# A change to a kernel

A Trainium2 kernel in Tile. Each change is traced through the code before it is run; then its result is given, and at the end why.

## The inputs

From the reference program:

~~~python
D_MODEL = 1024
BATCH = 1
SEQ = 256
DEPTH = 1
GRID_W = 64
CTX_LEN = 256
N_HEADS = 8
HEAD_DIM = 64
ATT_W = N_HEADS * HEAD_DIM
WIN_H = 8
WIN_W = 16
POOL_WINDOWS = (2, 4, 8, 16)
POOL_GROUPS = 4
POOL_DIM = 128
POOL_W = POOL_GROUPS * POOL_DIM
PROJ_W = 3 * ATT_W + POOL_W + 2 * D_MODEL
SPLIT_POINTS = (ATT_W, 2 * ATT_W, 3 * ATT_W, 3 * ATT_W + POOL_W, 3 * ATT_W + POOL_W + D_MODEL)
N_GROUPS = 4
EXPERTS_PER_GROUP = 8
N_EXPERTS = N_GROUPS * EXPERTS_PER_GROUP
TOP_K_EXPERT = 2
D_EXPERT = 512
N_MOD = 6
DEEPNORM_ALPHA = (2.0 * DEPTH) ** 0.25
DEEPNORM_BETA = (8.0 * DEPTH) ** -0.25
LN_EPS = 1e-5
NEG_INF = -1e30
kernel_name = "hybrid_natten_pool_hmoe_dit"
~~~

The reference program's inputs, by name, type and shape:

~~~text
x: float32 [1, 256, 1024]
c: float32 [1, 1024]
ctx: float32 [1, 256, 1024]
c_ctx: float32 [1024]
ln_in_g: float32 [1024]
ln_in_b: float32 [1024]
w_mod: float32 [1, 1024, 6144]
b_mod: float32 [1, 6144]
w_in: float32 [1, 1024, 4096]
rpb: float32 [1, 8, 15, 31]
w_pool_grp: float32 [1, 4, 128, 128]
pool_scale: float32 [1, 512]
w_attn_proj: float32 [1, 512, 1024]
w_pool_proj: float32 [1, 512, 1024]
w_out: float32 [1, 1024, 1024]
ln1_g: float32 [1, 1024]
ln1_b: float32 [1, 1024]
w_router_group: float32 [1, 1024, 4]
b_router_group: float32 [1, 4]
w_router_expert: float32 [1, 1024, 32]
b_router_expert: float32 [1, 32]
w_expert_gate: float32 [1, 32, 1024, 512]
w_expert_up: float32 [1, 32, 1024, 512]
w_expert_down: float32 [1, 32, 512, 1024]
ln2_g: float32 [1, 1024]
ln2_b: float32 [1, 1024]
~~~

## The kernel

This version passes the check below.

~~~python
from contextlib import ExitStack
import concourse.bass as bass
import concourse.tile as tile
from concourse import mybir
from concourse.bass import ds
from concourse._compat import with_exitstack
F32 = mybir.dt.float32
F32R = mybir.dt.float32r
BF = mybir.dt.bfloat16
I32 = mybir.dt.int32
AF = mybir.ActivationFunctionType
OP = mybir.AluOpType
AX = mybir.AxisListType
PSUM = bass.MemoryType.PSUM
D = 1024
KD = 8
T = 256
H = 8
NE = 32
FE = 512
CAP = 32
EG = 4
OV = 23
ALPHA = 2.0 ** 0.25
EPS = 1e-5
NEG = -1e30
WINS = (2, 4, 8, 16)
PIECES = ((0, 256, 512, 768, 1024), (0, 256, 512, 768, 1024))
@with_exitstack
def block_kernel(ctx, tc, x, cx, cols, rows, gate_bias, bands, w_mod, w_in, bias, w_grp, w_attn, w_pool, w_out,
                 w_rg, w_re, b_r, w_gate, w_up, w_down, out):
    nc = tc.nc
    P = 128
    keep = ctx.enter_context(tc.tile_pool(name="keep", bufs=1))
    longs = ExitStack()
    N = longs.enter_context(tc.tile_pool(name="N", bufs=1))
    ring = ctx.enter_context(tc.tile_pool(name="ring", bufs=8, side="right"))
    ps = ctx.enter_context(tc.tile_pool(name="ps", bufs=1, space=PSUM))
    V = nc.vector
    def acc(name):
        return ps.tile([P, 512], F32, tag="acc", bufs=4, name=name)
    def two(name):
        return ps.tile([P, 512], F32, tag="two", bufs=2, name=name)
    def tmpb(name):
        return ps.tile([P, 512], F32, tag="tmp", bufs=2, name=name)
    def big(shape, name):
        return ring.tile(shape, F32, tag="big", name=name)
    early, first = [True], [True]
    def fp(ins):
        return tc.keep_in_program_order(ins) if first[0] else ins
    def fx(ins):
        return tc.keep_in_program_order(ins) if early[0] else ins
    def split(hi, lo, src, low=None):
        fx(nc.scalar.copy(hi, src))
        fx((low or V).tensor_sub(lo, src, hi.bitcast(F32)))
    def mm3(o, ws, i0, ms, j0, start, stop):
        for n, (a, b) in enumerate(((0, 0), (0, 1), (1, 0))):
            fp(nc.tensor.matmul(o, lhsT=ws[a][i0], rhs=ms[b][j0], start=start and n == 0, stop=stop and n == 2,
                                skip_group_check=True))
    def flat(t):
        return t.rearrange("p a b -> p (a b)")
    ALL = slice(None)
    colt = keep.tile([P, 84], F32, name="colt")
    nc.sync.dma_start(colt, cols)
    G_IN, B_IN, B_SH, B_SC, C_LAT, C_CTX, L1G, L1B, B_SH2, B_SC2, P_SC = range(0, 88, 8)
    ident = keep.tile([P, P], F32, name="ident")
    nc.gpsimd.memset(ident, 1.0)
    nc.gpsimd.affine_select(ident, ident, pattern=[[1, P]], compare_op=OP.is_equal, fill=0.0, base=0,
                            channel_multiplier=-1)
    epst = keep.tile([P, 1], F32, name="epst")
    nc.gpsimd.memset(epst, EPS)
    selc = N.tile([P, 2], F32, name="selc")
    nc.gpsimd.tensor_add(selc, ident[:, 0:2], ident[:, 32:34])
    nc.gpsimd.tensor_add(selc, selc, ident[:, 64:66])
    nc.gpsimd.tensor_add(selc, selc, ident[:, 96:98])
    ones = N.tile([P, P], F32, name="ones")
    nc.gpsimd.memset(ones, 1.0)
    onesb = N.tile([P, P], BF, name="onesb")
    nc.gpsimd.memset(onesb, 1.0)
    before = N.tile([P, P], BF, name="before")
    nc.gpsimd.affine_select(before, onesb, pattern=[[1, P]], compare_op=OP.is_gt, fill=0.0, base=0,
                            channel_multiplier=-1)
    iota = keep.tile([P, CAP], F32, name="iota")
    nc.gpsimd.iota(iota, pattern=[[1, CAP]], base=1, channel_multiplier=0, allow_small_or_imprecise_dtypes=True)
    zeros = N.tile([P, 256], F32, name="zeros")
    nc.gpsimd.memset(zeros, 0.0)
    rev = N.tile([P, NE], F32, name="rev")
    nc.gpsimd.iota(rev, pattern=[[-1, NE]], base=NE, channel_multiplier=0, allow_small_or_imprecise_dtypes=True)
    hrow = [N.tile([P, D], F32, name=f"hrow{i}") for i in range(2)]
    g2b = keep.tile([P, D], F32, name="g2b")
    gbt = g2b[:, 0:512]
    sil = N.tile([P, KD, 32], F32, name="sil")
    kv = N.tile([P, 8, 512], F32, tag="k16", name="kv")
    kT, vr = kv[:, 0:4, :], kv[:, 4:8, :]
    xbs = ExitStack()
    XB = xbs.enter_context(tc.tile_pool(name="XB", bufs=2))
    wss = ExitStack()
    W = wss.enter_context(tc.tile_pool(name="W", bufs=4))
    xas = ExitStack()
    XA = xas.enter_context(tc.tile_pool(name="XA", bufs=2))
    gts = ExitStack()
    G = gts.enter_context(tc.tile_pool(name="G", bufs=1))
    atts = ExitStack()
    Q = atts.enter_context(tc.tile_pool(name="Q", bufs=1))
    S1 = atts.enter_context(tc.tile_pool(name="S1", bufs=2))
    ctxs = ExitStack()
    C = ctxs.enter_context(tc.tile_pool(name="C", bufs=2))
    def x4(X, name, dt=F32):
        return X.tile([P, D], dt, tag="x4", bufs=2, name=name)
    def moments(src, name):
        st = keep.tile([P, 2, 6], F32, tag="st", bufs=2, name=name + "st")
        for i in range(2):
            V.bn_stats(st[:, i, :], src[i])
        mv = keep.tile([P, 4], F32, tag="mv", bufs=4, name=name + "mv")
        V.bn_aggr(mv[:, 0:2], flat(st))
        nc.scalar.activation(mv[:, 2:3], mv[:, 1:2], AF.Sqrt, bias=epst, scale=1.0)
        V.reciprocal(mv[:, 3:4], mv[:, 2:3])
        return mv
    def halves(t):
        return [t[:, 512 * j:512 * j + 512] for j in range(2)]
    V.memset(sil, 0.0)
    for j, c0 in enumerate((C_LAT, C_CTX)):
        with tc.high_priority():
            nc.scalar.activation(sil[:, :, j], colt[:, c0:c0 + 8], AF.Silu)
    mu4 = N.tile([P, 4], F32, name="mu4")
    with tc.high_priority():
        nc.scalar.activation(mu4[:, 0:1], epst, AF.Sqrt)
    w_in_k = w_in.rearrange("(k p) f -> p k f", p=P)
    w_mod_k = w_mod.rearrange("(k p) f -> p k f", p=P)
    wqs, wms = {}, {}
    def load_mod(k):
        wms[k] = big([P, KD, 2, P], f"wm{k}")
        for s in range(2):
            nc.sync.dma_start(wms[k][:, :, s, :], w_mod_k[:, :, D * s + P * k:D * s + P * k + P])
    def load_qk(k):
        if k % 2 == 0:
            wqs[k] = wqs[k + 1] = big([P, 2, D], f"wq{k}")
        nc.sync.dma_start(wqs[k][:, k % 2, :], w_in_k[:, k, 0:D])
    xn = []
    def load_x(i):
        t = x4((XA, XB)[i // 2], f"xn{i}")
        nc.sync.dma_start(t, (x if i < 2 else cx)[P * (i % 2):P * (i % 2) + P, :])
        xn.append(t)
    for i in range(2):
        load_x(i)
    load_mod(0)
    load_qk(0)
    for i in range(2, 4):
        load_x(i)
    def spread(i):
        st = keep.tile([P, 2, 6], F32, tag="st", bufs=2, name=f"x{i}st")
        for j, t in enumerate(halves(xn[i])):
            fx(V.bn_stats(st[:, j, :], t))
        mv = keep.tile([P, 4], F32, tag="mv", bufs=4, name=f"x{i}mv")
        fx(V.bn_aggr(mv[:, 0:2], flat(st)))
        fx(nc.scalar.activation(mv[:, 2:3], mv[:, 1:2], AF.Sqrt, bias=epst, scale=1.0))
        return mv
    def normalise(i, mv):
        fx(V.reciprocal(mv[:, 3:4], mv[:, 2:3]))
        if i % 2:
            fx(V.tensor_scalar(xn[i], xn[i], mv[:, 0:1], mv[:, 3:4], op0=OP.subtract, op1=OP.mult))
        else:
            fx(V.scalar_tensor_tensor(mv[:, 2:3], mv[:, 0:1], -1.0, mv[:, 3:4], op0=OP.mult, op1=OP.mult))
            fx(nc.scalar.activation(xn[i], xn[i], AF.Identity, bias=mv[:, 2:3], scale=mv[:, 3:4]))
    def wsplit(src, name, low=None):
        hi = W.tile([P, 512], F32R, tag="whi", name=name + "h")
        lo = W.tile([P, 512], F32R, tag="wlo", name=name + "l")
        split(hi, lo, src, low)
        return hi, lo
    hL = G.tile([P, 2, KD, 256], F32R, name="hL")
    hC = C.tile([P, 2, KD, 256], F32R, bufs=1, name="hC")
    hTs = [(t[:, 0], t[:, 1]) for t in (hL, hC)]
    qa = [two(f"qa{i}") for i in range(2)]
    ka = [acc(f"ka{i}") for i in range(4)]
    bst = Q.tile([P, H, 6, 64], F32, name="bst")
    qT = Q.tile([P, 4, 256], F32, name="qT")
    def modulation(k):
        if k > 1:
            load_mod(k)
            load_qk(k)
        wm = wms[k]
        pm = tmpb(f"pm{k}")
        for j in range(KD):
            g = j % 4
            fp(nc.tensor.matmul(pm[32 * g:32 * g + 32, 0:256], lhsT=sil[:, j, :], rhs=wm[:, j], start=j < 4,
                                stop=j >= 4))
        pms = C.tile([P, 2, P], F32, tag="pms", name=f"pms{k}")
        fx(V.tensor_copy(flat(pms), pm[:, 0:256]))
        return pm, pms
    def modulation_columns(k, pm, pms):
        for s in range(2):
            tc.keep_in_program_order(nc.tensor.matmul(pm[:, 256 + 2 * s:258 + 2 * s], lhsT=pms[:, s, :], rhs=selc, start=True, stop=True))
        mc = C.tile([P, 2, 2], F32, tag="mc", name=f"mc{k}")
        fx(V.tensor_scalar(mc[:, 0], pm[:, 256:258], colt[:, B_SH + k:B_SH + k + 1], None, op0=OP.add))
        fx(V.tensor_scalar(mc[:, 1], pm[:, 258:260], colt[:, B_SC + k:B_SC + k + 1], 1.0, op0=OP.add, op1=OP.add))
        sc = C.tile([P, 2, 2], F32, tag="sc", name=f"sc{k}")
        fx(V.scalar_tensor_tensor(sc[:, 0], mc[:, 1], colt[:, B_IN + k:B_IN + k + 1], mc[:, 0], op0=OP.mult,
                               op1=OP.add))
        fx(V.tensor_scalar(sc[:, 1], mc[:, 1], colt[:, G_IN + k:G_IN + k + 1], None, op0=OP.mult))
        return sc
    def turn_x(k, js):
        pt = tmpb(f"pt{k}{js[0]}")
        for i in range(2 * js[0], 2 * js[-1] + 2):
            fp(nc.tensor.transpose(pt[:, P * i:P * i + P], xn[i][:, P * k:P * k + P], ident))
        return pt
    def modulate(k, sc, js, pt=None):
        pt = pt or turn_x(k, js)
        hm = C.tile([P, 512], F32, tag="hm", name=f"hm{k}{js[0]}")
        for j in js:
            hs = slice(256 * j, 256 * j + 256)
            fx(V.tensor_scalar(hm[:, hs], pt[:, hs], sc[:, 1, j:j + 1], sc[:, 0, j:j + 1], op0=OP.mult, op1=OP.add))
            split(hTs[j][0][:, k, :], hTs[j][1][:, k, :], hm[:, hs])
    def queries(k, ws):
        for m in range(4):
            mm3(qa[m // 2][:, 256 * (m % 2):256 * (m % 2) + 256], ws, (ALL, slice(P * m, P * m + P)),
                hTs[0], (ALL, k), k == 0 and m % 2 == 0, k == 7)
    def keys(k, ws, js=(0, 1)):
        for m in range(4):
            for j in js:
                mm3(ka[m][:, 256 * j:256 * j + 256], ws, (ALL, slice(P * m, P * m + P)), hTs[j], (ALL, k),
                    k == 0 and j == 0, k == 7)
    t = tmpb("warm0")
    for _ in range(12):
        tc.keep_in_program_order(nc.tensor.matmul(t[:, 0:256], lhsT=ones, rhs=zeros, start=True, stop=True))
    mv0 = spread(0)
    normalise(0, mv0)
    mv1 = spread(1)
    normalise(1, mv1)
    pt0 = turn_x(0, (0,))
    p0 = modulation(0)
    w0 = wqs[0][:, 0, :].rearrange("p (a b) -> p a b", a=2)
    ws0 = [[W.tile([P, 512], F32R, tag=t, name=f"w0{t}{a}") for t in ("whi", "wlo")] for a in range(2)]
    for a in range(2):
        fx(nc.scalar.copy(ws0[a][0], w0[:, a]))
    sc0 = modulation_columns(0, *p0)
    modulate(0, sc0, (0,), pt0)
    for a in range(2):
        fx(V.tensor_sub(ws0[a][1], w0[:, a], ws0[a][0].bitcast(F32)))
    queries(0, ws0[0])
    keys(0, ws0[1], (0,))
    mv2 = spread(2)
    mv3 = spread(3)
    normalise(2, mv2)
    normalise(3, mv3)
    modulate(0, sc0, (1,))
    keys(0, ws0[1], (1,))
    load_mod(1)
    load_qk(1)
    def splits(k):
        return [wsplit(wqs[k][:, k % 2, 512 * a:512 * a + 512], f"w{k}{a}") for a in range(2)]
    ws = splits(1)
    for k in range(KD):
        if k + 1 < KD:
            p = modulation(k + 1)
            pt = turn_x(k + 1, (0, 1))
        first[0] = False
        if k:
            queries(k, ws[0])
        old = ws
        if k + 1 < KD:
            modulate(k + 1, modulation_columns(k + 1, *p), (0, 1), pt)
            if k:
                ws = splits(k + 1)
        if k:
            keys(k, old[1])
        early[0] = k < 2
    for i in range(2):
        nc.scalar.activation(flat(qT[:, 2 * i:2 * i + 2, :]), qa[i], AF.Copy, scale=0.125)
    for m in range(4):
        V.tensor_copy(kT[:, m, :], ka[m])
    nc.sync.dma_start(bst, bias)
    gin, bin_ = (N.tile([P, D], F32, tag=f"bc{i}", name=f"gb{i}") for i in range(2))
    for i, t in enumerate((gin, bin_)):
        nc.sync.dma_start(t, rows[:, D * i:D * i + D].to_broadcast([P, D]))
    for i in range(2):
        V.tensor_mul(hrow[i], xn[i], gin)
        V.tensor_add(hrow[i], hrow[i], bin_)
    G2c = keep.tile([P, KD], F32, name="G2c")
    B2c = keep.tile([P, KD], F32, name="B2c")
    shc = N.tile([P, KD], F32, name="shc")
    scc = N.tile([P, KD], F32, name="scc")
    for j in range(4):
        nc.sync.dma_start(gbt[32 * j:32 * j + 1], gate_bias[j:j + 1])
    sums = []
    def mod_load(n, a):
        w = big([P, 4, 512], f"wr{n}{a}")
        nc.sync.dma_start(w, w_mod_k[:, 4 * a:4 * a + 4, 2048 + 512 * n:2560 + 512 * n])
        return w
    def mod_sum(n):
        pm = tmpb(f"pr{n}")
        for a in range(2):
            w = mod_load(n, a)
            for j in range(4):
                nc.tensor.matmul(pm[32 * j:32 * j + 32], lhsT=sil[:, 4 * a + j, :], rhs=w[:, j, :], start=a == 0,
                                 stop=a == 1, skip_group_check=True)
        ms = N.tile([P, 512], F32, tag="ms", bufs=2, name=f"ms{n}")
        nc.scalar.copy(ms.rearrange("q (b p) -> q p b", b=4), pm.rearrange("q (p b) -> q p b", b=4))
        sums.append((n, ms, True))
    part = {}
    def mod_half(n, a):
        if a == 0:
            part[n] = N.tile([P, 512], F32, tag="ms", bufs=2, name=f"ms{n}")
        ms, w, k = part[n], mod_load(n, a), 4 * a
        o = ms if n // 2 in (0, 3) else ms.rearrange("q (b p) -> q p b", b=4)
        for j in range(4):
            v = w[:, j, :] if n // 2 in (0, 3) else w[:, j, :].rearrange("q (p b) -> q p b", b=4)
            if k + j == 0:
                V.tensor_scalar(o, v, sil[:, 0, 0:1], None, op0=OP.mult)
            else:
                V.scalar_tensor_tensor(o, v, sil[:, k + j, 0:1], o, op0=OP.mult, op1=OP.add)
        if a == 0:
            return
        if n // 2 in (0, 3):
            r = 32 * (n % 2 + n // 6 * 2)
            V.tensor_add(ms[r:r + 1], ms[r:r + 1], gbt[r:r + 1])
        sums.append((n, ms, False))
    def mod_use():
        if not sums or sums[0][0] >= 6:
            return
        n, ms, quad = sums.pop(0)
        pb = tmpb(f"pb{n}")
        if n < 2:
            nc.tensor.matmul(pb, lhsT=ones, rhs=ms, start=True, stop=True)
            nc.scalar.copy(g1b[:, 512 * n:512 * n + 512], pb)
            return
        c = slice(4 * (n % 2), 4 * (n % 2) + 4)
        for b in range(4):
            nc.tensor.matmul(pb[:, b:b + 1], lhsT=ms[:, P * b:P * b + P], rhs=selc[:, 0:1] if quad else ones[:, 0:1],
                             start=True, stop=True)
        def cc(base):
            return colt[:, base + c.start:base + c.stop]
        if n < 4:
            V.tensor_add(shc[:, c], pb[:, 0:4], cc(B_SH2))
        else:
            V.tensor_add(scc[:, c], pb[:, 0:4], cc(B_SC2))
            V.scalar_tensor_tensor(G2c[:, c], scc[:, c], 1.0, cc(L1G), op0=OP.add, op1=OP.mult)
            V.scalar_tensor_tensor(B2c[:, c], scc[:, c], 1.0, cc(L1B), op0=OP.add, op1=OP.mult)
            V.tensor_add(B2c[:, c], B2c[:, c], shc[:, c])
    def scores(m):
        tt, c = m // 4, m % 4
        ss = [(two if m < 2 else acc)(f"s{m}{r}") for r in range(2)]
        for r in range(2):
            hr = slice(64 * r, 64 * r + 64)
            ins = nc.tensor.matmul(ss[r], lhsT=qT[hr, c, P * tt:P * tt + P], rhs=kT[hr, c, :], start=True, stop=True)
            if r or m > 1:
                tc.keep_in_program_order(ins)
        for r in range(2):
            soft(2 * m + r, ss[r])
    def soft(n, s):
        tt, h = n // 8, n % 8
        sb = S1.tile([P, 512], F32, tag="sb", bufs=4, name=f"sb{n}")
        mx = S1.tile([P, 8], F32, tag="mx", bufs=6, name=f"mx{n}")
        V.tensor_tensor_reduce(sb[:, 0:256], s[:, 0:256], flat(bst[:, h, 2 - 2 * tt:6 - 2 * tt, :]), 1.0,
                               -3.0e38, OP.add, OP.max, mx[:, 0:1])
        V.tensor_tensor_reduce(sb[:, 256:512], s[:, 256:512], zeros, 1.0, mx[:, 0:1], OP.add, OP.max, mx[:, 1:2])
        V.tensor_scalar(mx[:, 2:3], mx[:, 1:2], -1.0, None, op0=OP.mult)
        nc.scalar.activation(sb, sb, AF.Exp, bias=mx[:, 2:3], scale=1.0, accum_out=mx[:, 3:4])
        V.reciprocal(mx[:, 4:5], mx[:, 3:4])
        V.tensor_scalar(sb, sb, mx[:, 4:5], None, op0=OP.mult)
        sbs[n] = sb
    def turn_p(n):
        sb = sbs.pop(n)
        pt = tmpb(f"ptt{n}")
        for j in range(4):
            nc.tensor.transpose(pt[:, P * j:P * j + P], sb[:, P * j:P * j + P], ident)
        t = S.tile([P, 4, P], F32, tag="pT", bufs=4, name=f"pT{n}")
        nc.scalar.copy(flat(t), pt)
        pTs[n] = t
    sbs = {}
    for m in range(2):
        scores(m)
    g1b = N.tile([P, D], F32, tag="bc0", name="g1b")
    va = [acc(f"va{i}") for i in range(4)]
    for k in range(KD):
        if k % 4 == 0:
            wv = big([P, 4, 512], f"wv{k}")
            nc.sync.dma_start(wv, w_in_k[:, k:k + 4, 1024:1536])
        mod_use()
        if k in (1, 2, 4, 5):
            mod_half(k // 3, k % 3 - 1)
        ws = wsplit(wv[:, k % 4, :], f"wvs{k}")
        for i in range(4):
            mm3(va[i], hTs[i // 2], (ALL, k, slice(P * (i % 2), P * (i % 2) + P)), ws, (ALL, ALL), k == 0, k == 7)
    mod_use()
    for i in range(4):
        nc.scalar.copy(vr[:, i, :], va[i])
    ctxs.close()
    scrs = ExitStack()
    S = scrs.enter_context(tc.tile_pool(name="S", bufs=2))
    yaT = [x4(XA, f"yaT{i}", F32R).rearrange("p (k t) -> p k t", k=4) for i in range(2)]
    pTs = {}
    for i in range(1, 16, 2):
        turn_p(i - 1)
        turn_p(i)
        tt, m = i // 8, i % 8 // 2
        ts = slice(P * tt, P * tt + P)
        if m == 0:
            mod_use()
        if m == 1:
            mod_sum(2 + tt)
        if i < 12:
            scores(i // 2 + 2)
        po = tmpb(f"po{tt}{m}")
        for j in range(4):
            for r in range(2):
                ins = nc.tensor.matmul(po[64 * r:64 * r + 64, 0:P],
                                 lhsT=vr[:, j, 128 * m + 64 * r:128 * m + 64 * r + 64], rhs=pTs[i - 1 + r][:, j, :],
                                 start=j == 0, stop=j == 3)
                if i < 12 and j + r == 0:
                    tc.keep_in_program_order(ins)
        split(yaT[0][:, m, ts], yaT[1][:, m, ts], po[:, 0:P])
    scrs.close()
    atts.close()
    B = gts.enter_context(tc.tile_pool(name="B", bufs=1))
    ring2 = ctx.enter_context(tc.tile_pool(name="ring2", bufs=4, side="right"))
    wpa = N.tile([P, 4, D], F32, tag="k16", name="wpa")
    band = big([P, 4, 2, 256], "band")
    nc.sync.dma_start(band, bands)
    ur = B.tile([P, 2, 512], F32, name="ur")
    ua = [two(f"ua{i}") for i in range(2)]
    for k in range(KD):
        if k % 4 == 0:
            wu = big([P, 4, 512], f"wu{k}")
            nc.sync.dma_start(wu, w_in_k[:, k:k + 4, 1536:2048])
        mod_use()
        ws = wsplit(wu[:, k % 4, :], f"wus{k}")
        for i in range(2):
            mm3(ua[i], hTs[0], (ALL, k, slice(P * i, P * i + P)), ws, (ALL, ALL), k == 0, k == 7)
    for i in range(2):
        nc.scalar.copy(ur[:, i, :], ua[i])
    wgt = B.tile([P, 4, P], F32, name="wgt")
    nc.sync.dma_start(wgt, w_grp.rearrange("g i o -> i g o"))
    ypT = [x4(XB, f"ypT{i}", F32R).rearrange("p (k t) -> p k t", k=4) for i in range(2)]
    for g in range(4):
        pp = tmpb(f"pp{g}")
        for i, t0, t1 in ((0, 0, 136), (1, 136, 256), (1, 120, 136)):
            nc.tensor.matmul(pp[:, t0:t1], lhsT=ur[:, i, P * g:P * g + P], rhs=band[:, g, i, t0:t1],
                             start=i == 0, stop=i == 1, skip_group_check=True)
        pd = B.tile([P, 256], F32, tag="pd", bufs=2, name=f"pd{g}")
        nc.scalar.copy(pd, pp[:, 0:256])
        pq = tmpb(f"pq{g}")
        nc.tensor.matmul(pq[:, 0:256], lhsT=wgt[:, g, :], rhs=pd, start=True, stop=True)
        py = B.tile([P, 256], F32, tag="pd", bufs=2, name=f"py{g}")
        nc.scalar.activation(py, pq[:, 0:256], AF.Copy, scale=colt[:, P_SC + g:P_SC + g + 1])
        split(ypT[0][:, g, :], ypT[1][:, g, :], py)
    sg = [ring2.tile([P, KD, 256], F32, tag="big2", name=f"sg{b}") for b in range(2)]
    for b in range(2):
        ga = [acc(f"ga{b}{i}") for i in range(4)]
        for k in range(KD):
            if k % 2 == 0:
                wg = big([P, 2, D], f"wg{b}{k}")
                nc.sync.dma_start(wg, w_in_k[:, k:k + 2, 2048 + D * b:2048 + D * b + D])
            for j in range(2):
                ws = wsplit(wg[:, k % 2, 512 * j:512 * j + 512], f"wgs{b}{k}{j}", V)
                for m in range(4):
                    mm3(ga[2 * j + m // 2][:, 256 * (m % 2):256 * (m % 2) + 256], ws,
                        (ALL, slice(P * m, P * m + P)), hTs[0], (ALL, k), k == 0 and m % 2 == 0, k == 7)
            mod_use()
            if k in (1, 2, 4, 5):
                mod_half(4 + 2 * b + k // 3, k % 3 - 1)
        for i in range(4):
            nc.scalar.activation(flat(sg[b][:, 2 * i:2 * i + 2, :]), ga[i], AF.Sigmoid)
    gts.close()
    ring3 = ctx.enter_context(tc.tile_pool(name="ring3", bufs=3, side="right"))
    for b, w in enumerate((w_attn, w_pool)):
        wk = w.rearrange("(k p) f -> p k f", p=P)
        pj = [acc(f"pj{b}{i}") for i in range(4)]
        for k in range(4):
            if k % 2 == 0:
                wp = big([P, 2, D], f"wp{b}{k}") if b else wpa[:, k:k + 2, :]
                nc.sync.dma_start(wp, wk[:, k:k + 2, :])
            for j in range(2):
                ws = wsplit(wp[:, k % 2, 512 * j:512 * j + 512], f"wps{b}{k}{j}")
                for m in range(4):
                    mm3(pj[2 * j + m // 2][:, 256 * (m % 2):256 * (m % 2) + 256], ws,
                        (ALL, slice(P * m, P * m + P)), (yaT, ypT)[b], (ALL, k),
                        k == 0 and m % 2 == 0, k == 3)
            mod_use()
        if b == 0:
            xas.close()
            ring5 = ctx.enter_context(tc.tile_pool(name="ring5", bufs=1, side="right"))
        if b == 1:
            mT = N.tile([P, 2, KD, 256], F32R, tag="k16", name="mT")
        lows = []
        for i in range(4):
            s = flat(sg[b][:, 2 * i:2 * i + 2, :])
            if b == 0:
                V.tensor_mul(s, pj[i], s)
                continue
            tc.keep_in_program_order(V.tensor_mul(s, pj[i], s))
            o = flat(sg[0][:, 2 * i:2 * i + 2, :])
            tc.keep_in_program_order(V.tensor_add(o, o, s))
            hi, lo = (flat(mT[:, n, 2 * i:2 * i + 2, :]) for n in range(2))
            tc.keep_in_program_order(nc.scalar.copy(hi, o))
            lows.append((lo, o, hi))
            if i == 1:
                lo, o, hi = lows.pop(0)
                tc.keep_in_program_order(V.tensor_sub(lo, o, hi.bitcast(F32)))
        if lows:
            lo, o, hi = lows.pop(0)
            V.tensor_sub(lo, o, hi.bitcast(F32))
    rw = N.tile([P, D], F32, tag="bc1", name="rw")
    wr, GW, BW = (rw[:, 288 * i:288 * i + 288].rearrange("p (k e) -> p k e", k=KD) for i in range(3))
    wr4 = wr.rearrange("p (a b) e -> p a b e", a=2)
    for w, e in ((w_rg, slice(0, 4)), (w_re, slice(4, 36))):
        for a in range(2):
            nc.sync.dma_start(wr4[:, a, :, e], w.rearrange("(a p b) e -> a p b e", a=2, b=4)[a])
    V.tensor_mul(GW, wr, G2c.unsqueeze(2).to_broadcast([P, KD, 36]))
    V.tensor_mul(BW, wr, B2c.unsqueeze(2).to_broadcast([P, KD, 36]))
    gb = N.tile([P, 72], F32, name="gb")
    for i, t in enumerate((GW, BW)):
        V.tensor_reduce(gb[:, 36 * i:36 * i + 36], t.rearrange("p k e -> p e k"), axis=AX.X, op=OP.add)
    brow = N.tile([1, 36], F32, name="brow")
    nc.sync.dma_start(brow, b_r)
    V.tensor_add(gb[0:1, 36:72], gb[0:1, 36:72], brow)
    pgb = tmpb("pgb")[:, 0:72]
    nc.tensor.matmul(pgb, lhsT=ones, rhs=gb, start=True, stop=True)
    gbs = N.tile([P, 72], F32, name="gbs")
    V.tensor_copy(gbs, pgb)
    w_out_k = w_out.rearrange("(k p) f -> p k f", p=P)
    pls = [two(f"pl{i}") for i in range(2)]
    rT = [x4(XB, f"rT{j}").rearrange("p (k t) -> p k t", k=4) for j in range(2)]
    mT2 = (mT[:, 0], mT[:, 1])
    rst = [N.tile([P, 2, 6], F32, name=f"rst{i}") for i in range(2)]
    def logits(j, i):
        for k in range(4):
            nc.tensor.matmul(pls[i][:, 0:36], lhsT=rT[j][:, k, P * i:P * i + P], rhs=GW[:, 4 * j + k, :],
                             start=j == 0 and k == 0, stop=j == 1 and k == 3)
    for j in range(2):
        cs = slice(512 * j, 512 * j + 512)
        oa = [acc(f"oa{i}{j}") for i in range(2)]
        todo = []
        for k in range(KD):
            if k % 4 == 0:
                wo = big([P, 4, 512], f"wo{j}{k}")
                nc.sync.dma_start(wo, w_out_k[:, k:k + 4, cs])
            ws = wsplit(wo[:, k % 4, :], f"wos{j}{k}")
            while lows and k >= 3:
                lo, o, hi = lows.pop(0)
                tc.keep_in_program_order(V.tensor_sub(lo, o, hi.bitcast(F32)))
            if k < 4:
                for i in range(2):
                    mm3(oa[i], mT2, (ALL, k, slice(P * i, P * i + P)), ws, (ALL, ALL), k == 0, False)
            else:
                todo.append((k, ws))
        for i in range(2):
            ts = slice(P * i, P * i + P)
            for k, ws in todo:
                mm3(oa[i], mT2, (ALL, k, ts), ws, (ALL, ALL), False, k == 7)
            h = hrow[i][:, cs]
            V.tensor_mul(oa[i], oa[i], g1b[:, cs])
            V.scalar_tensor_tensor(h, h, ALPHA, oa[i], op0=OP.mult, op1=OP.add)
            V.bn_stats(rst[i][:, j, :], h)
            pt = tmpb(f"pth{i}{j}")
            hv = h.rearrange("p (q b) -> p b q", b=4)
            for k in range(4):
                nc.tensor.transpose(pt[:, P * k:P * k + P], hv[:, k, :], ident)
            nc.scalar.copy(rT[j][:, :, ts], pt.rearrange("p (a b) -> p a b", a=4))
        if j == 0:
            for i in range(2):
                logits(0, i)
    wss.close()
    ring4 = ctx.enter_context(tc.tile_pool(name="ring4", bufs=2, side="right"))
    mvs = []
    for i in range(2):
        logits(1, i)
    xbs.close()
    X = ctx.enter_context(tc.tile_pool(name="X", bufs=1, side="right"))
    lg = N.tile([P, 2, 36], F32, name="lg")
    hx = X.tile([P, 2, KD, P], F32, tag="hx", name="hx")
    for i in range(2):
        mv = N.tile([P, 5], F32, name=f"rmv{i}")
        V.bn_aggr(mv[:, 0:2], flat(rst[i]))
        nc.scalar.activation(mv[:, 2:3], mv[:, 1:2], AF.Sqrt, bias=epst, scale=1.0)
        V.reciprocal(mv[:, 3:4], mv[:, 2:3])
        V.tensor_scalar(mv[:, 4:5], mv[:, 3:4], -1.0, None, op0=OP.mult)
        mvs.append(mv)
    for i in range(2):
        V.scalar_tensor_tensor(lg[:, i, :], gbs[:, 0:36], mvs[i][:, 0:1], pls[i][:, 0:36], op0=OP.mult, op1=OP.subtract)
        V.scalar_tensor_tensor(lg[:, i, :], lg[:, i, :], mvs[i][:, 4:5], gbs[:, 36:72], op0=OP.mult, op1=OP.add)
    for i in range(2):
        V.tensor_tensor(mvs[i][:, 2:3], mvs[i][:, 0:1], mvs[i][:, 4:5], op=OP.mult)
        nc.scalar.activation(hx[:, i].rearrange("p (a b) q -> p a b q", a=2),
                             hrow[i].rearrange("p (a q b) -> p a b q", a=2, b=4), AF.Identity, bias=mvs[i][:, 2:3],
                             scale=mvs[i][:, 3:4])
    def rt(shape, name):
        return N.tile(shape, F32, name=name)
    def kt(shape, name):
        return keep.tile(shape, F32, name=name)
    def bc(a, n):
        return a.unsqueeze(2).to_broadcast([P, 2, n])
    def ttr(o, a, b, op, m):
        V.tensor_tensor_reduce(o, a, b, 1.0, -3.0e38, op, OP.max, m)
    g2 = []
    for j, (n, ms, _) in enumerate(sums):
        pb = acc(f"pg{j}")
        tc.keep_in_program_order(nc.tensor.matmul(pb, lhsT=ones, rhs=ms, start=True, stop=True))
        g2.append(pb)
    warm = two("warm")
    for _ in range(3):
        tc.keep_in_program_order(nc.tensor.matmul(warm[0:36], lhsT=lg[:, 1, :], rhs=hrow[1][:, 0:512], start=True, stop=True))
    gm = rt([P, 2], "gm")
    V.tensor_reduce(gm, lg[:, :, 0:4], axis=AX.X, op=OP.max)
    g4 = rt([P, 2, 4], "g4")
    gx = rt([P, 2], "gx")
    V.tensor_tensor(g4, lg[:, :, 0:4], bc(gm, 4), op=OP.is_equal)
    for i in range(2):
        ttr(g4[:, i], g4[:, i], rev[:, NE - 4:NE], OP.mult, gx[:, i:i + 1])
    for i in range(2):
        V.tensor_scalar(g4[:, i], g4[:, i], gx[:, i:i + 1], -3.0e38, op0=OP.not_equal, op1=OP.mult)
    se = [rt([P, 2, NE], f"se{j}") for j in range(2)]
    mm = rt([P, 2, 2], "mm")
    for i in range(2):
        ttr(se[0][:, i].rearrange("p (g e) -> p g e", g=4), lg[:, i, 4:36].rearrange("p (g e) -> p g e", g=4),
            g4[:, i, :].unsqueeze(2).to_broadcast([P, 4, 8]), OP.add, mm[:, i, 0:1])
    eq = [rt([P, 2, NE], f"eq{j}") for j in range(2)]
    oh = [kt([P, 2, NE], f"oh{j}") for j in range(2)]
    ox = rt([P, 2, 2], "ox")
    asg = N.tile([P, 2, NE], BF, name="asg")
    for j in range(2):
        V.tensor_tensor(eq[j], se[j], bc(mm[:, :, j], NE), op=OP.is_equal)
        for i in range(2):
            ttr(eq[j][:, i], eq[j][:, i], rev, OP.mult, ox[:, i, j:j + 1])
        for i in range(2):
            if j == 0:
                V.tensor_scalar(oh[0][:, i], eq[0][:, i], ox[:, i, 0:1], -3.0e38, op0=OP.is_equal, op1=OP.mult)
            else:
                V.scalar_tensor_tensor(asg[:, i], eq[1][:, i], ox[:, i, 1:2], oh[0][:, i], op0=OP.is_equal,
                                       op1=OP.add)
        if j == 0:
            for i in range(2):
                ttr(se[1][:, i], se[0][:, i], oh[0][:, i], OP.add, mm[:, i, 1:2])
            for i in range(2):
                V.tensor_scalar(oh[0][:, i], eq[0][:, i], ox[:, i, 0:1], None, op0=OP.is_equal)
    for i in range(2):
        V.tensor_scalar(oh[1][:, i], eq[1][:, i], ox[:, i, 1:2], None, op0=OP.is_equal)
    E = nc.gpsimd
    ge = kt([P, 2, 4], "ge")
    E.tensor_sub(ge, lg[:, :, 0:4], bc(gm, 4))
    nc.scalar.activation(ge, ge, AF.Exp)
    gs = kt([P, 2, 2], "gs")
    E.tensor_add(gs, ge[:, :, 0:2], ge[:, :, 2:4])
    E.tensor_add(gs[:, :, 0], gs[:, :, 0], gs[:, :, 1])
    ee = kt([P, 2], "ee")
    E.tensor_sub(ee, mm[:, :, 1], mm[:, :, 0])
    nc.scalar.activation(ee, ee, AF.Exp)
    for j in range(2):
        nc.scalar.copy(g2b[:, 512 * j:512 * j + 512], g2[j])
    dn = kt([P, 2], "dn")
    E.tensor_mul(dn, ee, gs[:, :, 0])
    E.tensor_add(dn, dn, gs[:, :, 0])
    pw = kt([P, 2, 2], "pw")
    V.reciprocal(pw[:, :, 0], dn)
    E.tensor_mul(pw[:, :, 1], pw[:, :, 0], ee)
    comb = keep.tile([P, 2, NE], F32, name="comb")
    E.tensor_mul(comb, oh[0], bc(pw[:, :, 0], NE))
    E.tensor_mul(oh[1], oh[1], bc(pw[:, :, 1], NE))
    E.tensor_add(comb, comb, oh[1])
    pos = keep.tile([P, 2, NE], F32, name="pos")
    for i in range(2):
        pl = tmpb(f"pc_{i}")
        if i == 1:
            nc.tensor.matmul(pl[:, 0:NE], lhsT=onesb, rhs=asg[:, 0, :], start=True, stop=False)
        nc.tensor.matmul(pl[:, 0:NE], lhsT=before, rhs=asg[:, i, :], start=i == 0, stop=True)
        V.scalar_tensor_tensor(pos[:, i, :], pl[:, 0:NE], 1.0, asg[:, i, :], op0=OP.add, op1=OP.mult)
    pl = tmpb("pcnt")
    for i in range(2):
        nc.tensor.matmul(pl[:, 0:NE], lhsT=onesb, rhs=asg[:, i, :], start=i == 0, stop=i == 1)
    cnt = keep.tile([P, NE + 1], I32, name="cnt")
    V.tensor_reduce(cnt[:, NE:NE + 1], pl[:, 0:NE], axis=AX.X, op=OP.max)
    V.tensor_copy(cnt[:, 0:NE], pl[:, 0:NE])
    longs.close()
    M = ctx.enter_context(tc.tile_pool(name="M", bufs=2))
    ring7 = ctx.enter_context(tc.tile_pool(name="ring7", bufs=3, side="right"))
    pinned = [False]
    def pin(ins):
        return tc.keep_in_program_order(ins) if pinned[0] else ins
    def mm(*a, **k):
        return pin(nc.tensor.matmul(*a, **k))
    def tr(*a):
        return pin(nc.tensor.transpose(*a))
    def dispatch(n, posv, combv, io, tag):
        w = n * CAP
        OH = keep.tile([P, 2, EG * CAP], F32, tag="OH", name="OH" + tag)[:, :, 0:w]
        OG = M.tile([P, 2, w], F32, tag="OG", name="OG" + tag)
        for i in range(2):
            o = OH[:, i, :].rearrange("p (e s) -> p e s", e=n)
            V.tensor_tensor(o, io.unsqueeze(1).to_broadcast([P, n, CAP]),
                            posv[:, i, :].unsqueeze(2).to_broadcast([P, n, CAP]), op=OP.is_equal)
        xg = M.tile([P, KD, w], F32, tag="xg", name="xg" + tag)
        def step(k2):
            pd = tmpb("pd" + tag + str(k2))
            for kk in range(2):
                k = 2 * k2 + kk
                for i in range(2):
                    mm(pd[:, w * kk:w * kk + w], lhsT=hx[:, i, k, :], rhs=OH[:, i, :], start=i == 0, stop=i == 1)
            for kk in range(2):
                k = 2 * k2 + kk
                src = pd[:, w * kk:w * kk + w]
                if kk:
                    nc.scalar.activation(xg[:, k, :], src, AF.Identity, bias=B2c[:, k:k + 1], scale=G2c[:, k:k + 1])
                else:
                    V.tensor_scalar(xg[:, k, :], src, G2c[:, k:k + 1], B2c[:, k:k + 1], op0=OP.mult, op1=OP.add)
            for i in range(2 if k2 == 3 else 0):
                o = OH[:, i, :].rearrange("p (e s) -> p e s", e=n)
                ins = V.tensor_tensor(OG[:, i, :].rearrange("p (e s) -> p e s", e=n), o,
                                      combv[:, i, :].unsqueeze(2).to_broadcast([P, n, CAP]), op=OP.mult)
                if tag == "d0":
                    tc.keep_in_program_order(ins)
        return xg, OG, step
    def gate_up(xg, c0, wgu, tag, mid=None):
        gu = two("gu" + tag)[:, 0:256].rearrange("p (a b) -> p a b", a=2)
        for k in range(KD):
            if mid:
                mid(k)
            w = wgu(k)
            for s in range(2):
                for f in range(4):
                    mm(gu[32 * f:32 * f + 32, s, :], lhsT=xg[:, k, c0:c0 + CAP], rhs=w[s][:, P * f:P * f + P],
                       start=k == 0 and s == 0, stop=k == 7, skip_group_check=True)
        si = M.tile([P, P], F32, tag="si", bufs=2, name="si" + tag)
        nc.scalar.activation(si, gu[:, 0, :], AF.Silu)
        sp = M.tile([P, P], F32, tag="sp", bufs=2, name="sp" + tag)
        def by_four(t):
            return t.rearrange("p (r k) -> p k r", k=4)
        V.tensor_mul(sp.rearrange("p (k r) -> p k r", k=4), by_four(gu[:, 1, :]), by_four(si))
        return sp
    def turn(si, tag):
        aT = M.tile([P, 4, CAP], F32, tag="aT", bufs=2, name="aT" + tag)
        V.transpose(flat(aT), si)
        return aT
    def down(aT, wd, ypt, par, tag):
        y = tmpb("y" + tag)
        for f in range(4):
            w = wd(f)
            for d in range(4):
                mm(y[32 * d:32 * d + 32, 0:256], lhsT=aT[:, f, :], rhs=w[:, 256 * d:256 * d + 256],
                   start=f == 0, stop=f == 3)
        yp = ypt()
        for d in range(4):
            V.tensor_mul(yp[32 * par:32 * par + 32, 256 * d:256 * d + 256], y[32 * d:32 * d + 32, 0:256],
                         g2b[32 * d:32 * d + 32, 256 * d:256 * d + 256])
        return yp
    def spread_back(OG, c0, n, tag):
        po = tmpb("pot" + tag)
        for i in range(2):
            tr(po[0:n, P * i:P * i + P], OG[:, i, c0:c0 + n], ident)
        OT = M.tile([P, 256], F32, tag="OT", bufs=1, name="OT" + tag)
        V.tensor_copy(OT[0:n], po[0:n, 0:256])
        return OT
    r1, r2, r3, r4 = (ring, "big"), (ring2, "big2"), (ring3, "big3"), (ring4, "big4")
    order = [r2] * 2 + [r3] * 3 + [r1] * 4 + [r2] * 2 + [r1] * 4 + [r4] * 2 + [(ring7, "big7")] * 3
    order.insert(5, (ring5, "big5"))
    slot = [0]
    def wtile(shape, name):
        r, t = order[slot[0] % len(order)]
        slot[0] += 1
        return r.tile(shape, F32, tag=t, name=name)
    def load_gate_up(e):
        ts = []
        for q in range(4):
            t = wtile([P, 4, 512], f"wgu{e}_{q}")
            w = (w_gate, w_up)[q % 2]
            nc.sync.dma_start(t, w[e].rearrange("(a p b) f -> a p b f", a=2, b=4)[q // 2])
            ts.append(t)
        return lambda k: [ts[k // 4 * 2 + s][:, k % 4, :] for s in range(2)]
    def load_down(e):
        ts = []
        for q in range(2):
            t = wtile([P, 2, D], f"wd{e}_{q}")
            wk = w_down[e].rearrange("(p k) f -> p k f", k=4)
            nc.sync.dma_start(t, wk[:, 2 * q:2 * q + 2, :])
            ts.append(t)
        return lambda f: ts[f // 2][:, f % 2, :]
    ya = [[acc(f"ya{i}{d}") for d in range(2)] for i in range(2)]
    def group(e0, n):
        es = slice(e0, e0 + n)
        return dispatch(n, pos[:, :, es], comb[:, :, es], iota, f"d{e0}")
    def overflow():
        with tc.For_i(0, NE, 1) as ev:
            mine = nc.values_load(cnt[0:1, ds(ev, 1)], min_val=0, max_val=T)
            def wgu(k):
                t = M.tile([P, 2, 512], F32, tag="yp", bufs=1, name=f"owg{k}")
                for s, w in enumerate((w_gate, w_up)):
                    nc.gpsimd.dma_start(t[:, s:s + 1, :],
                                      w[ds(ev, 1)].rearrange("o (a p b) f -> p (o a) b f", a=2, b=4)[:, k // 4, k % 4:k % 4 + 1, :])
                return [t[:, s, :] for s in range(2)]
            def wd(f):
                t = M.tile([P, 1, D], F32, tag="yp", bufs=1, name=f"owd{f}")
                nc.gpsimd.dma_start(t, w_down[ds(ev, 1)].rearrange("o (p k) f -> p (o k) f", k=4)[:, f:f + 1, :])
                return t[:, 0, :]
            def block(b):
                io = M.tile([P, CAP], F32, tag="io", bufs=1, name=f"io{b}")
                V.tensor_scalar(io, iota, float(CAP * b), None, op0=OP.add)
                xg, OG, step = dispatch(1, pe[:, 0, :].unsqueeze(2), pe[:, 1, :].unsqueeze(2), io, f"o{b}")
                si = gate_up(xg, 0, wgu, f"o{b}", lambda k: k % 2 or step(k // 2))
                yp = down(turn(si, f"o{b}"), wd, lambda: M.tile([P, D], F32, tag="yp", bufs=1, name=f"ypo{b}"), 0, f"o{b}")
                OT = spread_back(OG, 0, CAP, f"o{b}")
                for i in range(2):
                    for d in range(2):
                        cs = slice(512 * d, 512 * d + 512)
                        po = tmpb(f"po{b}{i}{d}")
                        mm(po, lhsT=OT[0:CAP, P * i:P * i + P], rhs=yp[0:CAP, cs], start=True,
                                         stop=True)
                        V.tensor_add(res[:, i, cs], res[:, i, cs], po)
            with tc.If(mine > CAP):
                pe = M.tile([P, 2, 2], F32, tag="pe", bufs=1, name="pe")
                V.tensor_copy(pe[:, 0, :].unsqueeze(2), pos[:, :, ds(ev, 1)])
                V.tensor_copy(pe[:, 1, :].unsqueeze(2), comb[:, :, ds(ev, 1)])
                block(1)
                for b in range(2, T // CAP):
                    with tc.If(mine > CAP * b):
                        block(b)
    def two_rows(i, name):
        r, t = wtile([P, 2, D], name + "r"), wtile([P, 2, D], name)
        nc.sync.dma_start(r[0:1], rows[:, D * i:D * i + 2 * D])
        for j in range(2):
            for d in range(2):
                c = slice(512 * d, 512 * d + 512)
                nc.gpsimd.partition_broadcast(t[:, j, c], r[0:1, j, c])
        return t
    def first_residual():
        r = wtile([P, 2, D], "res")
        l1 = two_rows(2, "l1")
        for i in range(2):
            o = r[:, i]
            for a in range(2):
                ov, gv = (t[:, 512 * a:512 * a + 512].rearrange("p (q b) -> p b q", b=4) for t in (o, l1[:, 0]))
                V.scalar_tensor_tensor(ov, hx[:, i, 4 * a:4 * a + 4, :], ALPHA, gv, op0=OP.mult, op1=OP.mult)
            V.scalar_tensor_tensor(o, l1[:, 1], ALPHA, o, op0=OP.mult, op1=OP.add)
        return r
    parts = sorted(((i, a, b) for i in range(2) for a, b in zip(PIECES[i], PIECES[i][1:])),
                   key=lambda t: (t[1] // 256 + t[0] * 1.5, t[1]))
    loaded, groups, acts, outs = {}, {}, {}, {}
    def last_two(e):
        for i in range(2):
            loaded[e + i] = (load_gate_up(e + i), {})
        for i, a, b in parts:
            wds = loaded[e + i][1]
            if a % 512 == 0:
                wds[a // 512] = wtile([P, 4, 512], f"wd{e + i}_{a // 512}")
            nc.sync.dma_start(wds[a // 512][:, :, a % 512:a % 512 + b - a],
                              w_down[e + i].rearrange("(p k) f -> p k f", k=4)[:, :, a:b])
    def load_ahead(e):
        if e < NE - 2:
            loaded[e] = (load_gate_up(e), load_down(e))
        elif e == NE - 2:
            last_two(e)
    def open_group(g):
        outs[g] = (spread_back(groups[g][1], 0, P, f"g{g}"), M.tile([P, D], F32, tag="yp", bufs=1, name=f"yp{g}"))
    def close_group(g):
        OT, yp = outs[g]
        for i in range(2):
            for d in range(2):
                mm(ya[i][d], lhsT=OT[:, P * i:P * i + P], rhs=yp[:, 512 * d:512 * d + 512], start=g == 0, stop=False)
    def prepare(g):
        groups[g] = group(EG * g, EG)
        return groups[g][2]
    load_ahead(0)
    load_ahead(1)
    step = prepare(0)
    acts_in = {}
    def old_work(e):
        acts[e] = turn(acts_in.pop(e), f"e{e}")
        if e % EG == 0:
            open_group(e // EG)
        down(acts[e], loaded[e][1], lambda: outs[e // EG][1], e % EG, f"e{e}")
        if e % EG == EG - 1:
            close_group(e // EG)
    def dispatch_next(g):
        step = prepare(g)
        for k2 in range(4):
            step(k2)
    for e in range(NE):
        if e == OV - 1:
            res = first_residual()
        load_ahead(e + 2)
        if e == NE - 4:
            l2 = two_rows(4, "l2")
        last = e >= NE - 2
        pinned[0] = e < 1 or last
        g, j = e // EG, e % EG
        def mid(k):
            if e == 0 and k % 2 == 0:
                step(k // 2)
            if e - 1 in acts_in and e - 1 < NE - 2 and k == 2:
                old_work(e - 1)
            if e == NE - 1 and k == 2:
                acts[e - 1] = turn(acts_in.pop(e - 1), f"e{e - 1}")
        acts_in[e] = gate_up(groups[g][0], CAP * j, loaded[e][0], f"e{e}", mid)
        if j == EG - 2 and e < NE - EG and e != OV - 1:
            dispatch_next(g + 1)
        if e == OV:
            old_work(e)
            most = nc.values_load(cnt[0:1, NE:NE + 1], min_val=0, max_val=T)
            with tc.If(most > CAP):
                was, pinned[0] = pinned[0], False
                overflow()
                pinned[0] = was
            dispatch_next(g + 1)
        if e == OV + 1:
            for i in range(2):
                for d in range(2):
                    mm(ya[i][d], lhsT=ident, rhs=res[:, i, 512 * d:512 * d + 512], start=False,
                                     stop=False)
    OT, yp = outs[NE // EG - 1]
    fx = tc.keep_in_program_order
    stats = [M.tile([P, 2, 6], F32, name=f"fst{i}", bufs=1) for i in range(2)]
    def piece(n, e, c, w):
        y = (two, tmpb)[n // 2 % 2](f"yl{n}")
        wd = loaded[NE - 2 + e][1][c // 512]
        for f in range(4):
            for d in range(4):
                o = c % 512 + w * d
                mm(y[32 * d:32 * d + 32, 0:w], lhsT=acts[NE - 2 + e][:, f, :], rhs=wd[:, f, o:o + w],
                   start=f == 0, stop=f == 3)
        p = 64 + 32 * e
        for d in range(4):
            o = slice(c + w * d, c + w * d + w)
            fx(V.tensor_mul(yp[p:p + 32, o], y[32 * d:32 * d + 32, 0:w], g2b[32 * d:32 * d + 32, o]))
    def gather(c0, c1):
        for i in range(2):
            t = ya[i][c0 // 512]
            mm(t[:, c0 % 512:c0 % 512 + c1 - c0], lhsT=OT[:, P * i:P * i + P], rhs=yp[:, c0:c1], start=False,
               stop=c1 % 512 == 0)
            if c1 % 512 == 0:
                fx(V.bn_stats(stats[i][:, c0 // 512, :], t))
    ready = []
    for n, (i, a, b) in enumerate(parts):
        piece(n, i, a, (b - a) // 4)
        if n == 0:
            acts[NE - 1] = turn(acts_in.pop(NE - 1), f"e{NE - 1}")
        while ready:
            gather(*ready.pop(0))
        if i:
            ready.append((a, b))
    gather(*ready.pop(0))
    l2g, l2b = l2[:, 0], l2[:, 1]
    fin = X.tile([P, 2, D], F32, tag="hx", name="fin")
    mvs = []
    for i in range(2):
        mv = M.tile([P, 5], F32, name=f"fmv{i}", bufs=1)
        fx(V.bn_aggr(mv[:, 0:2], flat(stats[i])))
        nc.scalar.activation(mv[:, 2:3], mv[:, 1:2], AF.Sqrt, bias=epst, scale=1.0)
        mvs.append(mv)
    def first(i, d):
        cs = slice(512 * d, 512 * d + 512)
        fx(V.scalar_tensor_tensor(fin[:, i, cs], ya[i][d], mvs[i][:, 0:1], l2g[:, cs], op0=OP.subtract, op1=OP.mult))
    def second(i, d):
        cs = slice(512 * d, 512 * d + 512)
        f = fin[:, i, cs]
        if i == 0:
            fx(nc.scalar.activation(f, f, AF.Copy, scale=mvs[i][:, 3:4]))
            fx(nc.gpsimd.tensor_add(f, f, l2b[:, cs]))
        else:
            fx(V.scalar_tensor_tensor(f, f, mvs[i][:, 3:4], l2b[:, cs], op0=OP.mult, op1=OP.add))
    def write(i, d):
        cs = slice(512 * d, 512 * d + 512)
        fx(nc.sync.dma_start(out[P * i:P * i + P, cs], fin[:, i, cs]))
    for i in range(2):
        for d in range(2):
            first(i, d)
            if d == 0:
                fx(V.reciprocal(mvs[i][:, 3:4], mvs[i][:, 2:3]))
            if i == 0:
                second(i, d)
    for d in range(2):
        second(1, d)
    for d in range(2):
        for i in range(2):
            write(i, d)
def kernel(**inputs):
    import numpy as np
    import concourse.bacc as bacc
    from concourse.bass_utils import run_bass_kernel_spmd as run
    a = {k: np.asarray(v) for k, v in inputs.items()}
    def col(v):
        return np.asarray(v).reshape(-1, 128).T
    def pair(v):
        return np.asarray(v).reshape(2, 128, 4).transpose(1, 0, 2).reshape(128, 8)
    b_mod = a["b_mod"][0]
    arrays = {}
    arrays["x"] = a["x"][0]
    arrays["ctx"] = a["ctx"][0]
    arrays["cols"] = np.concatenate(
        [col(a["ln_in_g"]), col(a["ln_in_b"]), col(b_mod[0:1024]), col(b_mod[1024:2048]), col(a["c"][0]),
         col(a["c_ctx"]), pair(a["ln1_g"][0]), pair(a["ln1_b"][0]), pair(b_mod[3072:4096]), pair(b_mod[4096:5120]),
         col(a["pool_scale"][0])], axis=1)
    arrays["rows"] = np.concatenate(
        [a["ln_in_g"], a["ln_in_b"], a["ln1_g"][0], a["ln1_b"][0], a["ln2_g"][0], a["ln2_b"][0]])[None]
    arrays["gate_bias"] = np.concatenate([b_mod[2048:3072].reshape(2, 512), b_mod[5120:6144].reshape(2, 512)])
    s, t = np.arange(256)[:, None], np.arange(256)[None, :]
    bands = []
    for w in WINS:
        lo, hi = np.maximum(t - w // 2, 0), np.minimum(t + w // 2, 256)
        bands.append(((s >= lo) & (s < hi)) / np.float32(hi - lo) - (s == t))
    arrays["bands"] = np.stack(bands).astype(np.float32).reshape(4, 2, 128, 256).transpose(2, 0, 1, 3)
    arrays["w_mod"] = a["w_mod"][0]
    arrays["w_in"] = a["w_in"][0]
    qc = np.arange(64)
    col_off = np.clip(qc[None, :] - qc[:, None], -15, 15) + 15
    col_start = np.clip(qc - 8, 0, 48)[:, None]
    col_off = np.where((qc[None, :] >= col_start) & (qc[None, :] < col_start + 16), col_off, 31)
    row_off = np.arange(6)[None, :] + 5 - np.arange(2)[:, None]
    rpb = np.concatenate([a["rpb"][0], np.full((H, 15, 1), NEG, np.float32)], axis=2)
    bias = rpb[:, row_off[:, :, None, None], col_off[None, None]]
    arrays["bias"] = bias.transpose(1, 3, 0, 2, 4).reshape(128, 8, 6, 64)
    for n in ("w_pool_grp", "w_attn_proj", "w_pool_proj", "w_out", "w_router_group", "w_router_expert"):
        arrays[n] = a[n][0]
    arrays["b_r"] = np.concatenate([a["b_router_group"][0], a["b_router_expert"][0]])[None]
    for n in ("w_expert_gate", "w_expert_up", "w_expert_down"):
        arrays[n] = a[n][0]
    nc = bacc.Bacc("TRN2", target_bir_lowering=False, num_devices=1)
    feed, args = {}, []
    for n, v in arrays.items():
        v = np.ascontiguousarray(v)
        feed[f"in_{n}_dram"] = v
        args.append(nc.dram_tensor(f"in_{n}_dram", v.shape, mybir.dt.from_np(v.dtype), kind="ExternalInput").ap())
    args.append(nc.dram_tensor("out_0_dram", (T, D), F32, kind="ExternalOutput").ap())
    with tile.TileContext(nc) as tc:
        block_kernel(tc, *args)
    r = run(nc, [feed], core_ids=[0])
    return r.results[0]["out_0_dram"].reshape(1, T, D)
~~~

## The check

Each version is built for the chip and then run in the instruction-level simulator with its race detector on. The run must end, and the outputs must be finite and agree with the reference within bounds. A version can fail by a data race, a semaphore race, a deadlock, NaN or inf, wrong values, a read of memory that it has not written, or a refusal by the build. The simulator fills memory that was never written with NaN and refuses most reads of bytes that still belong to an earlier tile. Tile gives a tile its slot at its first write; tiles of one tag take their slots in the order in which the code first writes them, while other ready work may be reordered; a deadlock over slots is found when the kernel is built.

## Change 1, to the kernel above

~~~diff
--- before.py
+++ after.py
@@ -671,7 +671,7 @@
     V.tensor_copy(cnt[:, 0:NE], pl[:, 0:NE])
     longs.close()
     M = ctx.enter_context(tc.tile_pool(name="M", bufs=2))
-    ring7 = ctx.enter_context(tc.tile_pool(name="ring7", bufs=3, side="right"))
+    ring7 = ctx.enter_context(tc.tile_pool(name="ring7", bufs=4, side="right"))
     pinned = [False]
     def pin(ins):
         return tc.keep_in_program_order(ins) if pinned[0] else ins
@@ -682,7 +682,7 @@
     def dispatch(n, posv, combv, io, tag):
         w = n * CAP
         OH = keep.tile([P, 2, EG * CAP], F32, tag="OH", name="OH" + tag)[:, :, 0:w]
-        OG = M.tile([P, 2, w], F32, tag="OG", name="OG" + tag)
+        OG = M.tile([P, 2, w], F32, tag="OG", bufs=1, name="OG" + tag)
         for i in range(2):
             o = OH[:, i, :].rearrange("p (e s) -> p e s", e=n)
             V.tensor_tensor(o, io.unsqueeze(1).to_broadcast([P, n, CAP]),
@@ -718,15 +718,15 @@
                 for f in range(4):
                     mm(gu[32 * f:32 * f + 32, s, :], lhsT=xg[:, k, c0:c0 + CAP], rhs=w[s][:, P * f:P * f + P],
                        start=k == 0 and s == 0, stop=k == 7, skip_group_check=True)
-        si = M.tile([P, P], F32, tag="si", bufs=2, name="si" + tag)
+        si = M.tile([P, P], F32, tag="si", bufs=1, name="si" + tag)
         nc.scalar.activation(si, gu[:, 0, :], AF.Silu)
-        sp = M.tile([P, P], F32, tag="sp", bufs=2, name="sp" + tag)
+        sp = M.tile([P, P], F32, tag="sp", bufs=1, name="sp" + tag)
         def by_four(t):
             return t.rearrange("p (r k) -> p k r", k=4)
         V.tensor_mul(sp.rearrange("p (k r) -> p k r", k=4), by_four(gu[:, 1, :]), by_four(si))
         return sp
     def turn(si, tag):
-        aT = M.tile([P, 4, CAP], F32, tag="aT", bufs=2, name="aT" + tag)
+        aT = M.tile([P, 4, CAP], F32, tag="aT", bufs=1, name="aT" + tag)
         V.transpose(flat(aT), si)
         return aT
     def down(aT, wd, ypt, par, tag):
@@ -749,7 +749,7 @@
         V.tensor_copy(OT[0:n], po[0:n, 0:256])
         return OT
     r1, r2, r3, r4 = (ring, "big"), (ring2, "big2"), (ring3, "big3"), (ring4, "big4")
-    order = [r2] * 2 + [r3] * 3 + [r1] * 4 + [r2] * 2 + [r1] * 4 + [r4] * 2 + [(ring7, "big7")] * 3
+    order = [r2] * 2 + [r3] * 3 + [r1] * 4 + [r2] * 2 + [r1] * 4 + [r4] * 2 + [(ring7, "big7")] * 4
     order.insert(5, (ring5, "big5"))
     slot = [0]
     def wtile(shape, name):
~~~

### Trace

1. The hunks.
 - Hunk 1: `ring7` grows from 3 to 4 slots (tag `big7`, right side).
 - Hunk 2: `OG` in pool `M` goes from 2 slots to 1.
 - Hunk 3: `si`, `sp` and `aT` go from 2 slots to 1.
 - Hunk 4: `order` lists `big7` four times, so its cycle goes from 21 to 22 entries (18 others, `ring5` included, plus 4).

2. Space. Right side, 8 KiB slots: ring 8, ring2 4, ring3 3, ring5 1, ring4 2, ring7 4, plus `hx` at 8 KiB. That is 23 × 8192 = 188416 bytes. With small tiles rounded to 32 bytes, `keep` is about 7808: `g2b` 4096, `OH` 1024, `ident` 512, `oh` 512, `colt` 352, `comb` and `pos` 512, the rest small. `M`: OG 1024, xg 2 × 4096, si, sp and aT 1536, OT 1024, yp 4096, io 128, pe 32, stats 128, fmv 64, which is 16224. The total is 212448 against about 208 KiB. The Trainium skill's SBUF page gives about 208 KiB usable after the descriptor scratch. It fits by only a few hundred bytes, so a refusal is not shown, though the margin is thin.

3. Ring cycle. Each ring occurs in `order` as often as it has slots: big 8, big2 4, big3 3, big4 2, big5 1, big7 4. Could `res` block a later load? It is taken at e=22 and last read at e=24. After it come l1r, l1 and the six tiles each of experts 24, 25 and 26, 20 tiles, so its slot is not due again before that read. At e=28, `last_two` takes 12 and `l2` two more; the oldest of these wait for finished experts or for expert 28, whose matmuls depend on none of the new tiles. No cycle.

4. `OG`, one slot. Group 0's OG is written in step 3 of e=0 and read by `open_group(0)` inside `old_work(0)` at e=1. Group 1's is written by `dispatch_next(1)` at e=2, after that read in code. Middle: group 5 is opened at e=21; e=22 skips its dispatch because of `e != OV - 1`; at e=23 the overflow blocks and then group 6 take the slot. Last: group 7 is written at e=26 and read at e=29, group 6's having been read at e=25. Every last read precedes the next first write.

5. `si` and `sp`, one slot. `si` is read only by the `V.tensor_mul` that follows it. `sp(e)` is read by `turn`, called at k == 2 of expert e+1, before `sp(e+1)` is written at the end of that `gate_up`. At e=23 `old_work(e)` reads it at once. At e=31 the line `if e == NE - 1 and k == 2:` turns sp30 before sp31 is written. These close.

6. `aT` in the loop. `old_work` does `turn` and then `down`, whose matmuls are aT's only readers, in the same call. aT29 is finished with in `old_work(29)` at e=30, so aT30 may take the slot at e=31, k=2. Unlike the others, aT30 gets no `down` there: it stays in `acts[30]` for the tail.

7. `aT` in the tail. Do aT30 and aT31 live together? The sort key is `t[1] // 256 + t[0] * 1.5`: expert 30 has keys 0, 1, 2, 3 and expert 31 has 1.5, 2.5, 3.5, 4.5. The order of `parts` is 30@0, 30@256, 31@0, 30@512, 31@256, 30@768, 31@512, 31@768. After n == 0 the code runs `acts[NE - 1] = turn(acts_in.pop(NE - 1), ...)`, the first write of aT31. With one slot this must wait for the release of aT30, which depends on all its accessors. Those include pieces n = 1, 3 and 5, through `lhsT=acts[NE - 2 + e][:, f, :]`.

8. Can pieces 3 and 5 run ahead of piece 2? Piece 2 needs aT31. `last = e >= NE - 2` leaves `pinned[0]` True after the loop, so `mm` goes through `tc.keep_in_program_order`; piece 2's matmuls precede piece 3's on TensorE. So aT31 waits for piece 5, piece 5 follows piece 2, and piece 2 waits for aT31. PSUM order closes the same ring without the pin: pieces 4 and 5 both use `two`, first written in code order, and piece 4 needs aT31 while piece 5 must follow it. With two slots aT31 had its own.

9. Weighing. The cycle depends on no data and no timing; it stands on any schedule, and slots are assigned when the kernel is built. The only rival is the space sum, which fits narrowly. The forecast is a deadlock over the single `aT` slot, found at build.

Verdict before the run: it deadlocks (chance of passing: 3 in 100).

### Result

The version deadlocked.

~~~text
DeadlockException: Deadlock detected!
Tile aTe31_7862 (needed by I-7863, InstStreamTranspose from kernel.py::730) is waiting for a slot of tag 'aT' of pool 'M' (bufs=1); all of that tag's slots are held by aTe30_7785.
If the tiles on a line above must be live at the same time, raise bufs= for their tag or give some of them another tag.
  line 1020, in kernel: with tile.TileContext(nc) as tc:
~~~

## Trying a fix

Step 7 found it: the transpose at line 730 needs aTe31 while aTe30 holds the one `aT` slot. With the pieces in this order, the repair needs separate storage for aTe31. The `si` slot has the same 512 bytes and its tile is dead by then, so it costs none of step 2's margin.

~~~diff
--- before.py
+++ after.py
@@ -726,6 +726,6 @@
         V.tensor_mul(sp.rearrange("p (k r) -> p k r", k=4), by_four(gu[:, 1, :]), by_four(si))
         return sp
-    def turn(si, tag):
-        aT = M.tile([P, 4, CAP], F32, tag="aT", bufs=1, name="aT" + tag)
+    def turn(si, tag, kind="aT"):
+        aT = M.tile([P, 4, CAP], F32, tag=kind, bufs=1, name="aT" + tag)
         V.transpose(flat(aT), si)
         return aT
@@ -930,5 +930,5 @@
         piece(n, i, a, (b - a) // 4)
         if n == 0:
-            acts[NE - 1] = turn(acts_in.pop(NE - 1), f"e{NE - 1}")
+            acts[NE - 1] = turn(acts_in.pop(NE - 1), f"e{NE - 1}", "si")
         while ready:
             gather(*ready.pop(0))
~~~

The last `si` tile is read only by the `V.tensor_mul` that writes the last `sp`, which the transpose reads, so that slot is free without any piece. No later tile takes tag `si`. Both tiles are 512 bytes, so the total stays 212448 against about 208 KiB. The remaining risks are that thin margin, if space is judged after scheduling, and a fault in the new ring cycle that the deadlock hid; neither shows in the code. Chance of passing: 90 in 100.

The patched version passed the check.

The run confirms that moving `aTe31` to the `si` slot removes the deadlock and that space and the new ring cycle pass the check; the patched version was not run on a chip. It cures the fault without a new wait on a piece, gives up no part of the change, and keeps `aT` at one slot. By step 2's sum, `bufs=2` for `aT` would bring the total to 212960, above the about 212,800 bytes that a kernel can use.

## Why change 1 failed

The deciding rule is that a tile waits for a free slot of its tag, so two tiles cannot share one slot when a read of the first must come after a read of the second. The message shows the wait for the slot; that piece 2 closes the cycle is read from the code. Before the change the same tail was protected by `bufs=2` for `aT`.

On a chip. The build stops while the instructions are being ordered, so no program exists and nothing reaches a chip.

The trace in hindsight. Steps 6 to 8 decided it, and they hold. Step 3 is inexact where it says that the oldest of the tiles taken at e=28 wait for finished experts or for expert 28: six of them follow expert 27's tiles, and expert 27's `down` runs only in `old_work(27)` at k == 2 of e=28. Those matmuls need none of the new tiles either, so its conclusion of no cycle stands. The message named only the `aT` slot and proved nothing about the rest, but the patched version ends with one slot each for `OG`, `si` and `sp` and four for `ring7`, so no second fault of the check lay behind the deadlock.

To carry over. When a tag's `bufs` is cut to one, check the tail separately from the loop: if any read of the first tile must come after a read of the second, whether by a program-order pin or by the order of other slots, the second can never get the slot. A tag with a slot at least as large, whose last tile has no reader that writes or waits on the second tile, can hold it.
